# A change to a kernel

A Trainium2 kernel in Tile for eight cores. Each change is traced through the code before it is run; then its result is given, and at the end why.

## The reference

~~~python
import math
import jax, jax.numpy as jnp
from jax import lax
import numpy as np
D_MODEL = 1024
BATCH = 1
SEQ = 1024
DEPTH = 2
CHUNK = 64
N_A_LAYERS = DEPTH // 2
N_B_LAYERS = DEPTH - N_A_LAYERS
RET_HEADS = 8
RET_QK_DIM = D_MODEL // RET_HEADS
RET_V_DIM = 2 * RET_QK_DIM
RET_QK_WIDTH = RET_HEADS * RET_QK_DIM
RET_WIDTH = RET_HEADS * RET_V_DIM
RET_IN_WIDTH = 2 * RET_QK_WIDTH + 2 * RET_WIDTH
DIFF_HEADS = 8
DIFF_HEAD_DIM = D_MODEL // (2 * DIFF_HEADS)
DIFF_V_DIM = 2 * DIFF_HEAD_DIM
DIFF_QK_WIDTH = DIFF_HEADS * 2 * DIFF_HEAD_DIM
DIFF_WIDTH = DIFF_HEADS * DIFF_V_DIM
DIFF_IN_WIDTH = DIFF_QK_WIDTH + DIFF_WIDTH
KV_WIDTH = DIFF_QK_WIDTH + DIFF_WIDTH
ROPE_THETA = 10000.0
Q_BLOCK = 128
EPS = 1e-6
kernel_name = "yoco_retention_diffattn_sandwich"
def rmsnorm(x, g):
    xf = x.astype(jnp.float32)
    y = xf * lax.rsqrt(jnp.mean(xf * xf, axis=-1, keepdims=True) + EPS)
    return (y * g.astype(jnp.float32)).astype(x.dtype)
def rope(x):
    s, dim = x.shape[1], x.shape[-1]
    half = dim // 2
    inv = ROPE_THETA ** (-jnp.arange(half, dtype=jnp.float32) / half)
    ang = jnp.arange(s, dtype=jnp.float32)[:, None] * inv[None, :]
    shape = (1, s) + (1,) * (x.ndim - 3) + (half,)
    cos = jnp.cos(ang).reshape(shape)
    sin = jnp.sin(ang).reshape(shape)
    xf = x.astype(jnp.float32)
    x1, x2 = xf[..., :half], xf[..., half:]
    return jnp.concatenate([x1 * cos - x2 * sin, x1 * sin + x2 * cos], axis=-1).astype(x.dtype)
def retention(q, k, v):
    b, s, h, dk = q.shape
    dv = v.shape[-1]
    n = s // CHUNK
    log_gamma = jnp.log1p(-jnp.exp2(-5.0 - jnp.arange(h, dtype=jnp.float32)))
    pos = jnp.arange(CHUNK, dtype=jnp.float32)
    diff = pos[:, None] - pos[None, :]
    decay_mask = jnp.where(diff[None] >= 0,
                           jnp.exp(jnp.maximum(diff, 0.0)[None] * log_gamma[:, None, None]),
                           0.0)
    q_decay = jnp.exp((pos[None, :] + 1.0) * log_gamma[:, None])[:, :, None]
    k_decay = jnp.exp((CHUNK - 1.0 - pos[None, :]) * log_gamma[:, None])[:, :, None]
    chunk_decay = jnp.exp(CHUNK * log_gamma)[None, :, None, None]
    def to_chunks(t):
        return t.astype(jnp.float32).reshape(b, n, CHUNK, h, t.shape[-1]).transpose(1, 0, 3, 2, 4)
    qc = to_chunks(q)
    kc = to_chunks(k) * (dk ** -0.5)
    vc = to_chunks(v)
    scores = jnp.einsum('nbhid,nbhjd->nbhij', qc, kc) * decay_mask[None, None]
    intra = jnp.einsum('nbhij,nbhje->nbhie', scores, vc)
    def step(state, inp):
        q_i, k_i, v_i = inp
        inter = jnp.einsum('bhcd,bhde->bhce', q_i * q_decay, state)
        state = state * chunk_decay + jnp.einsum('bhcd,bhce->bhde', k_i * k_decay, v_i)
        return state, inter
    state0 = jnp.zeros((b, h, dk, dv), jnp.float32)
    _, inter = lax.scan(step, state0, (qc, kc, vc))
    o = (intra + inter).transpose(1, 0, 3, 2, 4).reshape(b, s, h, dv)
    mu = jnp.mean(o, axis=-1, keepdims=True)
    var = jnp.mean(jnp.square(o - mu), axis=-1, keepdims=True)
    return (o - mu) * lax.rsqrt(var + EPS)
def diff_attention(q, k, v, lam):
    b, s, h, _, dh = q.shape
    dv = v.shape[-1]
    nblk = s // Q_BLOCK
    scale = dh ** -0.5
    qb = q.reshape(b, nblk, Q_BLOCK, h, 2, dh).transpose(1, 0, 2, 3, 4, 5)
    kf = k.astype(jnp.float32)
    vf = v.astype(jnp.float32)
    key_chunk = jnp.arange(s) // CHUNK
    neg = jnp.finfo(jnp.float32).min
    def block(args):
        q_i, i = args
        q_chunk = (i * Q_BLOCK + jnp.arange(Q_BLOCK)) // CHUNK
        mask = key_chunk[None, :] <= q_chunk[:, None]
        sc = jnp.einsum('bqhtd,bkhtd->bhtqk', q_i.astype(jnp.float32), kf) * scale
        p = jax.nn.softmax(jnp.where(mask, sc, neg), axis=-1)
        w = p[:, :, 0] - lam * p[:, :, 1]
        return jnp.einsum('bhqk,bkhe->bqhe', w, vf)
    out = lax.map(block, (qb, jnp.arange(nblk)))
    return out.transpose(1, 0, 2, 3, 4).reshape(b, s, h, dv)
def setup_float32(seed: int = 0) -> dict:
    key = jax.random.key(0)
    ks = jax.random.split(key, 16)
    f32 = jnp.float32
    def nrm(k, shape, scale):
        return jax.random.normal(k, shape, f32) * scale
    return {
        "x": nrm(ks[0], (BATCH, SEQ, D_MODEL), 1.0),
        "pre_norm": 1.0 + nrm(ks[1], (DEPTH, D_MODEL), 0.02),
        "post_norm": 1.0 + nrm(ks[2], (DEPTH, D_MODEL), 0.02),
        "w_in_a": nrm(ks[3], (N_A_LAYERS, D_MODEL, RET_IN_WIDTH), D_MODEL ** -0.5),
        "w_out_a": nrm(ks[4], (N_A_LAYERS, RET_WIDTH, D_MODEL), RET_WIDTH ** -0.5),
        "kv_norm": 1.0 + nrm(ks[5], (D_MODEL,), 0.02),
        "w_kv": nrm(ks[6], (D_MODEL, KV_WIDTH), D_MODEL ** -0.5),
        "w_in_b": nrm(ks[7], (N_B_LAYERS, D_MODEL, DIFF_IN_WIDTH), D_MODEL ** -0.5),
        "lam_q1": nrm(ks[8], (N_B_LAYERS, DIFF_HEAD_DIM), 0.1),
        "lam_k1": nrm(ks[9], (N_B_LAYERS, DIFF_HEAD_DIM), 0.1),
        "lam_q2": nrm(ks[10], (N_B_LAYERS, DIFF_HEAD_DIM), 0.1),
        "lam_k2": nrm(ks[11], (N_B_LAYERS, DIFF_HEAD_DIM), 0.1),
        "sub_norm_b": 1.0 + nrm(ks[12], (N_B_LAYERS, DIFF_V_DIM), 0.02),
        "w_out_b": nrm(ks[13], (N_B_LAYERS, DIFF_WIDTH, D_MODEL), DIFF_WIDTH ** -0.5),
    }
def reference_float32(x, pre_norm, post_norm, w_in_a, w_out_a, kv_norm, w_kv, w_in_b,
              lam_q1, lam_k1, lam_q2, lam_k2, sub_norm_b, w_out_b):
    b, s, _ = x.shape
    k_shared = None
    v_shared = None
    for layer in range(DEPTH):
        h = rmsnorm(x, pre_norm[layer])
        if layer < N_A_LAYERS:
            proj = h @ w_in_a[layer]
            q = proj[..., :RET_QK_WIDTH].reshape(b, s, RET_HEADS, RET_QK_DIM)
            k = proj[..., RET_QK_WIDTH:2 * RET_QK_WIDTH].reshape(b, s, RET_HEADS, RET_QK_DIM)
            v = proj[..., 2 * RET_QK_WIDTH:2 * RET_QK_WIDTH + RET_WIDTH].reshape(b, s, RET_HEADS, RET_V_DIM)
            gate = proj[..., 2 * RET_QK_WIDTH + RET_WIDTH:]
            o = retention(rope(q), rope(k), v).reshape(b, s, RET_WIDTH)
            y = (o.astype(x.dtype) * jax.nn.silu(gate)) @ w_out_a[layer]
        else:
            j = layer - N_A_LAYERS
            if k_shared is None:
                kv = rmsnorm(x, kv_norm) @ w_kv
                k_shared = rope(kv[..., :DIFF_QK_WIDTH].reshape(b, s, DIFF_HEADS, 2, DIFF_HEAD_DIM))
                v_shared = kv[..., DIFF_QK_WIDTH:].reshape(b, s, DIFF_HEADS, DIFF_V_DIM)
            lambda_init = 0.8 - 0.6 * math.exp(-0.3 * layer)
            lam = (jnp.exp(jnp.sum(lam_q1[j].astype(jnp.float32) * lam_k1[j].astype(jnp.float32)))
                   - jnp.exp(jnp.sum(lam_q2[j].astype(jnp.float32) * lam_k2[j].astype(jnp.float32)))
                   + lambda_init)
            proj = h @ w_in_b[layer - N_A_LAYERS]
            q = rope(proj[..., :DIFF_QK_WIDTH].reshape(b, s, DIFF_HEADS, 2, DIFF_HEAD_DIM))
            gate = proj[..., DIFF_QK_WIDTH:]
            o = diff_attention(q, k_shared, v_shared, lam)
            o = rmsnorm(o, sub_norm_b[j]) * (1.0 - lambda_init)
            o = o.reshape(b, s, DIFF_WIDTH).astype(x.dtype)
            y = (o * jax.nn.silu(gate)) @ w_out_b[j]
        x = x + rmsnorm(y, post_norm[layer])
    return x
_drawn_inputs = setup_float32
def setup_float32(seed=0):
    import zlib
    import numpy as np
    out = dict(_drawn_inputs(seed))
    spreads = {}
    factors = {'kv_norm': 3.019, 'lam_k1': 8.0, 'lam_q2': 8.0, 'sub_norm_b': 5.363}
    for name, (base, spread) in spreads.items():
        noise = np.random.default_rng([zlib.crc32(name.encode()), seed]).standard_normal(out[name].shape)
        drawn = base * np.exp(spread * noise) if base else spread * noise
        out[name] = __import__('jax').numpy.asarray(drawn.astype(out[name].dtype))
    for name, factor in factors.items():
        out[name] = (out[name] * factor).astype(out[name].dtype)
    return out
def setup_inputs():
    return {k: jnp.asarray(v).astype(jnp.bfloat16) for k, v in setup_float32(0).items()}
def reference(**inputs):
    out = reference_float32(**{k: v.astype(jnp.float32) for k, v in inputs.items()})
    return jax.tree.map(lambda v: v.astype(jnp.bfloat16), out)
~~~

## The kernel

This version passes the check below.

~~~python
import math
import numpy as np
import concourse.bass as bass
from concourse import mybir
FP = mybir.dt.float32
BF = mybir.dt.bfloat16
ACT = mybir.ActivationFunctionType
ALU = mybir.AluOpType
AX = mybir.AxisListType
S = 1024
D = 1024
P = 128
NT = 8
EPS = 1e-6
LAMBDA_INIT = 0.8 - 0.6 * math.exp(-0.3)
NEG = -1.0e30
def input_shard_spec():
    return {}
def _tables():
    pos = np.arange(S, dtype=np.float32)
    out = []
    for half in (64, 32):
        inv = (10000.0 ** (-np.arange(half, dtype=np.float32) / half)).astype(np.float32)
        ang = pos[:, None] * inv[None, :]
        cs = np.stack([np.cos(ang), np.sin(ang)], axis=1)
        out.append(np.ascontiguousarray(cs.reshape(NT, P, 2, half).transpose(1, 0, 2, 3)).astype(np.float32))
    h = np.arange(8, dtype=np.float64)
    lg = np.log1p(-np.exp2(-5.0 - h))
    p = np.arange(S, dtype=np.float64) - 512.0
    dq = np.exp(p[None, :] * lg[:, None])
    dk = np.exp(-p[None, :] * lg[:, None]) * (128.0 ** -0.5)
    dec = np.stack([dq, dk], axis=-1).reshape(8, NT, P, 2).transpose(0, 2, 1, 3)
    out.append(np.ascontiguousarray(dec).astype(np.float32))
    return out
def kernel(tc, ins, outs):
    nc = tc.nc
    out = outs[0]
    x = ins["x"][0]
    w_in_a, w_out_a = ins["w_in_a"][0], ins["w_out_a"][0]
    w_kv, w_in_b, w_out_b = ins["w_kv"], ins["w_in_b"][0], ins["w_out_b"][0]
    groups = [list(range(8))]
    V, A, PE, G = nc.vector, nc.scalar, nc.tensor, nc.gpsimd
    csa_np, csb_np, dec_np = _tables()
    csa_d = nc.inline_tensor(csa_np.reshape(P, -1), name="csa_tab")
    csb_d = nc.inline_tensor(csb_np.reshape(P, -1), name="csb_tab")
    dec_d = nc.inline_tensor(dec_np.reshape(8 * P, -1), name="dec_tab")
    pid = nc.partition_id()
    from contextlib import ExitStack
    with ExitStack() as es:
        cp = es.enter_context(tc.sbuf_pool(name="const", bufs=1))
        wp = es.enter_context(tc.sbuf_pool(name="work", bufs=2))
        ps = es.enter_context(tc.psum_pool(name="ps", bufs=1))
        def big():
            return ps.tile([P, 1024], FP, name="big", tag="big", bufs=2)
        def tb():
            return ps.tile([P, 8, P], BF, name="tb", tag="tb", bufs=1)
        def mf(n):
            return ps.tile([P, n], FP, name="mf", tag="m", bufs=2)
        def mb(n):
            return ps.tile([P, n], BF, name="mb", tag="m", bufs=2)
        xt = [cp.tile([P, D], BF, name=f"x{t}") for t in range(NT)]
        wa = [cp.tile([P, 4, 768], BF, name=f"wa{g}") for g in range(2)]
        g0 = cp.tile([P, 8], BF, name="g0")
        nc.sync.dma_start(out=xt[0][:], in_=x[0:P])
        A.dma_start(out=g0[:], in_=ins["pre_norm"][0].rearrange("(k p) -> p k", p=P))
        def load_wa(g):
            rows = w_in_a[g * 512:(g + 1) * 512].rearrange("(k p) c -> p k c", p=P)
            for i, (o, base, n) in enumerate([(0, 0, 128), (128, 1024, 128), (256, 2048, 256), (512, 4096, 256)]):
                (nc.sync, A)[i % 2].dma_start(out=wa[g][:, :, o:o + n], in_=rows[:, :, bass.ds(pid * n + base, n)])
        load_wa(0)
        csa = cp.tile([P, NT, 2, 64], FP, name="csa")
        dec = cp.tile([P, NT, 2], FP, name="dec")
        A.dma_start(out=csa[:].rearrange("p a b c -> p (a b c)"), in_=csa_d[:, :])
        A.dma_start(out=dec[:].rearrange("p a b -> p (a b)"), in_=dec_d[bass.ds(pid * P, P), :])
        nc.sync.dma_start(out=xt[1][:], in_=x[P:2 * P])
        load_wa(1)
        for t in range(2, NT):
            nc.sync.dma_start(out=xt[t][:], in_=x[t * P:(t + 1) * P])
        xo = cp.tile([P, D], BF, name="xo")
        nc.sync.dma_start(out=xo[:], in_=x[bass.ds(pid * P, P), :])
        gp = [cp.tile([P, D], BF, name=f"gp{i}") for i in range(2)]
        nc.sync.dma_start(out=gp[0][:], in_=ins["post_norm"][0:1].to_broadcast([P, D]))
        woa = [cp.tile([P, 4, D], BF, name=f"woa{i}") for i in range(4)]
        for i in range(4):
            nc.sync.dma_start(out=woa[i][:], in_=w_out_a[i * 512:(i + 1) * 512].rearrange("(k p) c -> p k c", p=P))
        wb = cp.tile([P, 8, 512], BF, name="wb")
        for seg, (src, base) in enumerate([(w_in_b, 0), (w_kv, 0), (w_kv, 1024), (w_in_b, 1024)]):
            nc.sync.dma_start(
                out=wb[:, :, seg * P:(seg + 1) * P],
                in_=src.rearrange("(k p) c -> p k c", p=P)[:, :, bass.ds(pid * P + base, P)],
            )
        g1 = cp.tile([P, 8], BF, name="g1")
        gk = cp.tile([P, 8], BF, name="gk")
        nc.sync.dma_start(out=g1[:], in_=ins["pre_norm"][1].rearrange("(k p) -> p k", p=P))
        nc.sync.dma_start(out=gk[:], in_=ins["kv_norm"].rearrange("(k p) -> p k", p=P))
        gsb = cp.tile([P, 1], BF, name="gsb")
        nc.sync.dma_start(out=gsb[:], in_=ins["sub_norm_b"].rearrange("o p -> p o"))
        csb = cp.tile([P, NT, 2, 32], FP, name="csb")
        nc.sync.dma_start(out=csb[:].rearrange("p a b c -> p (a b c)"), in_=csb_d[:, :])
        lamv = cp.tile([P, 4, 64], BF, name="lamv")
        for i, n in enumerate(["lam_q1", "lam_k1", "lam_q2", "lam_k2"]):
            nc.sync.dma_start(out=lamv[:, i, :], in_=ins[n][0:1].to_broadcast([P, 64]))
        nc.sync.dma_start(out=gp[1][:], in_=ins["post_norm"][1:2].to_broadcast([P, D]))
        wob = [cp.tile([P, 4, D], BF, name=f"wob{i}") for i in range(2)]
        for i in range(2):
            nc.sync.dma_start(out=wob[i][:], in_=w_out_b[i * 512:(i + 1) * 512].rearrange("(k p) c -> p k c", p=P))
        ident = cp.tile([P, P], BF, name="ident")
        G.memset(ident[:], 1.0)
        G.affine_select(out=ident[:], in_=ident[:], compare_op=ALU.is_equal, fill=0.0, base=0,
                        pattern=[[-1, P]], channel_multiplier=1)
        cmask = cp.tile([P, P], BF, name="cmask")
        G.memset(cmask[:], 1.0)
        G.affine_select(out=cmask[:], in_=cmask[:], compare_op=ALU.is_ge, fill=0.0, base=0,
                        pattern=[[1, P]], channel_multiplier=-1)
        mhalf = cp.tile([P, 1], FP, name="mhalf")
        G.memset(mhalf[:], -0.5)
        mrow = cp.tile([1, P], BF, name="mrow")
        G.memset(mrow[:, 0:64], NEG)
        G.memset(mrow[:, 64:128], 0.0)
        orow = cp.tile([1, 64], BF, name="orow")
        G.memset(orow[:], 1.0)
        def rsqrt_from(dst, ss, n, tag):
            ms = wp.tile([P, 1], FP, name="ms", tag=tag)
            V.tensor_scalar(ms[:], ss, 1.0 / n, EPS, ALU.mult, ALU.add)
            G.tensor_tensor(dst, ms[:], mhalf[:], ALU.pow)
        was = wa
        g0f = cp.tile([P, 8], FP, name="g0f")
        V.tensor_copy(g0f[:], g0[:])
        for g in range(2):
            for j in range(4):
                k = 4 * g + j
                junk = wp.tile([P, 256], BF, name="junk", tag="junk")
                sm = wp.tile([P, 1], FP, name="sm", tag="sm")
                A.activation(junk[:], wa[g][:, j, 256:512], ACT.Copy, accum_out=sm[:])
                mn = wp.tile([P, 1], FP, name="mn", tag="mn")
                V.tensor_scalar_mul(mn[:], sm[:], 1.0 / 256)
                V.tensor_scalar(was[g][:, j, 256:512], wa[g][:, j, 256:512], mn[:], g0f[:, k:k + 1],
                                ALU.subtract, ALU.mult)
                V.tensor_scalar_mul(was[g][:, j, 0:256], wa[g][:, j, 0:256], g0f[:, k:k + 1])
                V.tensor_scalar_mul(was[g][:, j, 512:768], wa[g][:, j, 512:768], g0f[:, k:k + 1])
        oT = cp.tile([P, 8, 2, P], BF, name="oT")
        oTr = cp.tile([P, 8, 2, P], BF, name="oTr")
        x1T = cp.tile([P, 8, P], BF, name="x1T")
        x1Ta = cp.tile([P, 8, 8, P], BF, name="x1Ta")
        r1 = cp.tile([P, 1], FP, name="r1")
        r1a = cp.tile([P, 8, 1], FP, name="r1a")
        snd2 = cp.tile([P, 8, P], BF, name="snd2")
        rcv2 = cp.tile([P, 8, P], BF, name="rcv2")
        x2 = cp.tile([P, D], BF, name="x2")
        x2a = cp.tile([P, 8, D], BF, name="x2a")
        state = ps.tile([P, 256], FP, name="state", tag="st", bufs=1)
        cc = es.enter_context(tc.collective(
            replica_groups=groups,
            shared_outs=[oTr[:], x1Ta[:], r1a[:], rcv2[:], x2a[:]], sems=8))
        for t in range(NT):
            xT = wp.tile([P, 8, P], BF, name="xT", tag="xT")
            pt = tb()
            for k in range(8):
                PE.transpose(pt[:, k, :], xt[t][:, k * P:(k + 1) * P], ident[:])
            V.tensor_copy(xT[:, 0:4, :], pt[:, 0:4, :])
            A.copy(xT[:, 4:8, :], pt[:, 4:8, :])
            ss = wp.tile([P, 1], FP, name="ssx", tag="ssx")
            sq = wp.tile([P, D], BF, name="sqx", tag="sqx")
            A.activation(sq[:], xt[t][:], ACT.Square, accum_out=ss[:])
            rs = wp.tile([P, 1], FP, name="rsx", tag="rsx")
            rsqrt_from(rs[:], ss[:], D, "msx")
            rd = wp.tile([P, 2], FP, name="rd", tag="rd")
            V.tensor_scalar_mul(rd[:], dec[:, t, :], rs[:])
            pj = big()
            for k in range(8):
                wk = was[k // 4][:, k % 4, :]
                PE.matmul(pj[:, 0:512], xT[:, k, :], wk[:, 0:512], start=(k == 0), stop=(k == 7))
                PE.matmul(pj[:, 512:768], xT[:, k, :], wk[:, 512:768], start=(k == 0), stop=(k == 7))
            t1 = wp.tile([P, 2, 2, 64], FP, name="t1", tag="t1")
            u = wp.tile([P, 2, 2, 64], FP, name="u", tag="u")
            for i in range(2):
                src = pj[:, i * P:(i + 1) * P].rearrange("p (h c) -> p h c", h=2)
                V.scalar_tensor_tensor(t1[:, i], src, rd[:, i:i + 1],
                                       csa[:, t, 0:1, :].to_broadcast([P, 2, 64]), ALU.mult, ALU.mult)
                V.scalar_tensor_tensor(u[:, i], src, rd[:, i:i + 1],
                                       csa[:, t, 1:2, :].to_broadcast([P, 2, 64]), ALU.mult, ALU.mult)
            qk = wp.tile([P, 2, 2, 64], BF, name="qk", tag="qk")
            V.tensor_tensor(qk[:, :, 0, :], t1[:, :, 0, :], u[:, :, 1, :], ALU.subtract)
            V.tensor_tensor(qk[:, :, 1, :], t1[:, :, 1, :], u[:, :, 0, :], ALU.add)
            v = wp.tile([P, 256], BF, name="v", tag="v")
            A.activation(v[:], pj[:, 256:512], ACT.Copy, scale=rs[:])
            sg = wp.tile([P, 256], BF, name="sg", tag="sg")
            A.activation(sg[:], pj[:, 512:768], ACT.Silu, scale=rs[:])
            pq = mb(256)
            for i in range(2):
                PE.transpose(pq[:, i * P:(i + 1) * P], qk[:, i].rearrange("p h c -> p (h c)"), ident[:])
            qkT = wp.tile([P, 2, P], BF, name="qkT", tag="qkT")
            V.tensor_copy(qkT[:].rearrange("p a b -> p (a b)"), pq[:])
            psc = mf(P)
            PE.matmul(psc[:], qkT[:, 1, :], qkT[:, 0, :], start=True, stop=True)
            sT = wp.tile([P, P], BF, name="sT", tag="sT")
            V.tensor_tensor(sT[:], psc[:], cmask[:], ALU.mult)
            po = mf(256)
            if t > 0:
                PE.matmul(po[:], qkT[:, 0, :], st_bf[:], start=True, stop=False)
            PE.matmul(po[:], sT[:], v[:], start=(t == 0), stop=True)
            if t < NT - 1:
                PE.matmul(state[:], qk[:, 1].rearrange("p h c -> p (h c)"), v[:], start=(t == 0), stop=True,
                          skip_group_check=True)
                st_bf = wp.tile([P, 256], BF, name="st_bf", tag="st_bf")
                A.copy(st_bf[:], state[:])
            so = wp.tile([P, 1], FP, name="so", tag="so")
            sqo = wp.tile([P, 256], BF, name="sqo", tag="sqo")
            A.activation(sqo[:], po[:], ACT.Square, accum_out=so[:])
            ro = wp.tile([P, 1], FP, name="ro", tag="ro")
            rsqrt_from(ro[:], so[:], 256, "mso")
            og = wp.tile([P, 256], BF, name="og", tag="og")
            V.scalar_tensor_tensor(og[:], po[:], ro[:], sg[:], ALU.mult, ALU.mult)
            pot = mb(256)
            for i in range(2):
                PE.transpose(pot[:, i * P:(i + 1) * P], og[:, i * P:(i + 1) * P], ident[:])
            V.tensor_copy(oT[:, t].rearrange("p a b -> p (a b)"), pot[:])
        g1f = cp.tile([P, 8], FP, name="g1f")
        V.tensor_copy(g1f[:], g1[:])
        gkf = cp.tile([P, 8], FP, name="gkf")
        V.tensor_copy(gkf[:], gk[:])
        g1q = cp.tile([P, 8], FP, name="g1q")
        V.tensor_scalar_mul(g1q[:], g1[:], 0.125)
        for k in range(8):
            G.tensor_scalar_mul(wb[:, k, 0:128], wb[:, k, 0:128], g1q[:, k:k + 1])
            G.tensor_scalar_mul(wb[:, k, 128:384], wb[:, k, 128:384], gkf[:, k:k + 1])
            G.tensor_scalar_mul(wb[:, k, 384:512], wb[:, k, 384:512], g1f[:, k:k + 1])
        gsf = cp.tile([P, 1], FP, name="gsf")
        V.tensor_scalar_mul(gsf[:], gsb[:], 1.0 - LAMBDA_INIT)
        cc.remote_dma_broadcast_einops(
            oTr[:].rearrange("p r h c -> p r (h c)"), oT[:].rearrange("p s h c -> p s (h c)"),
            remote_sem=cc.sems[0], rearrange="R p S f -> S p R f")
        cc.wait_inc(cc.sems[0], 16, acquire=[oTr[:]])
        def out_proj(lhs, rhs, nk, gpost, resid, dst):
            y = big()
            ss2 = wp.tile([P, 2], FP, name="ss2", tag="ss2")
            gy = wp.tile([P, D], FP, name="gy", tag="gy", bufs=1)
            for h in range(2):
                sl = slice(h * 512, (h + 1) * 512)
                for k in range(nk):
                    PE.matmul(y[:, sl], lhs(k), rhs(k)[:, sl], start=(k == 0), stop=(k == nk - 1))
                sq = wp.tile([P, 512], BF, name="sqy", tag="sqy")
                A.activation(sq[:], y[:, sl], ACT.Square, accum_out=ss2[:, h:h + 1])
                V.tensor_tensor(gy[:, sl], y[:, sl], gpost[:, sl], ALU.mult)
            ssum = wp.tile([P, 1], FP, name="ssum", tag="ssum")
            V.tensor_add(ssum[:], ss2[:, 0:1], ss2[:, 1:2])
            ry = wp.tile([P, 1], FP, name="ry", tag="ry")
            rsqrt_from(ry[:], ssum[:], D, "msy")
            for h in range(2):
                sl = slice(h * 512, (h + 1) * 512)
                V.scalar_tensor_tensor(dst[:, sl], gy[:, sl], ry[:], resid[:, sl], ALU.mult, ALU.add)
            return gy, ry
        x1b = cp.tile([P, D], BF, name="x1b")
        gy1, ry1 = out_proj(lambda k: oTr[:, k // 2, k % 2, :], lambda k: woa[k // 4][:, k % 4, :], 16,
                            gp[0], xo, x1b)
        x1f = cp.tile([P, D], FP, name="x1f")
        pt = tb()
        for j in range(4):
            for k in (2 * j, 2 * j + 1):
                PE.transpose(pt[:, k, :], x1b[:, k * P:(k + 1) * P], ident[:])
            if j % 2 == 0:
                V.tensor_copy(x1T[:, 2 * j:2 * j + 2, :], pt[:, 2 * j:2 * j + 2, :])
            else:
                A.copy(x1T[:, 2 * j:2 * j + 2, :], pt[:, 2 * j:2 * j + 2, :])
            cc.remote_dma_broadcast_einops(
                x1Ta[:, :, 2 * j:2 * j + 2, :].rearrange("p r k c -> p r (k c)"),
                x1T[:, 2 * j:2 * j + 2, :].rearrange("p k c -> p (k c)"),
                remote_sem=cc.sems[1 + j], repeat="R p f -> S p R f")
        ss1 = wp.tile([P, 1], FP, name="ss1", tag="ss1")
        sq1 = wp.tile([P, D], BF, name="sq1", tag="sqx")
        A.activation(sq1[:], x1b[:], ACT.Square, accum_out=ss1[:])
        rsqrt_from(r1[:], ss1[:], D, "ms1")
        cc.remote_dma_broadcast_einops(r1a[:], r1[:], remote_sem=cc.sems[5], repeat="R p f -> S p R f")
        for j in range(4):
            cc.wait_inc(cc.sems[1 + j], 16, acquire=[x1Ta[:, :, 2 * j:2 * j + 2, :]])
        cc.wait_inc(cc.sems[5], 16, acquire=[r1a[:]])
        V.scalar_tensor_tensor(x1f[:], gy1[:], ry1[:], xo[:], ALU.mult, ALU.add)
        lp = wp.tile([P, 2], FP, name="lp", tag="lp")
        lj = wp.tile([P, 2, 64], FP, name="lj", tag="lj")
        V.tensor_tensor(lj[:], lamv[:].rearrange("p (a b) c -> p a b c", b=2)[:, :, 0, :],
                        lamv[:].rearrange("p (a b) c -> p a b c", b=2)[:, :, 1, :], ALU.mult)
        V.reduce_sum(lp[:], lj[:], axis=AX.X)
        le = wp.tile([P, 2], FP, name="le", tag="le")
        A.activation(le[:], lp[:], ACT.Exp)
        nlam = cp.tile([P, 1], FP, name="nlam")
        V.tensor_sub(nlam[:], le[:, 1:2], le[:, 0:1])
        V.tensor_scalar_add(nlam[:], nlam[:], -LAMBDA_INIT)
        r1h = cp.tile([P, 8], FP, name="r1h")
        V.tensor_scalar_mul(r1h[:], r1a[:, :, 0], 0.5)
        qT = cp.tile([P, NT, P], BF, name="qT")
        kT = cp.tile([P, NT * P], BF, name="kT")
        vb = cp.tile([P, NT, P], BF, name="vb")
        gs = cp.tile([P, NT, P], BF, name="gs")
        def b_evac(t, pj):
            r = r1a[:, t, :]
            t1 = wp.tile([P, 8, 32], FP, name="t1b", tag="t1")
            u = wp.tile([P, 8, 32], FP, name="ub", tag="u")
            src = pj[:, 0:256].rearrange("p (g c) -> p g c", g=8)
            V.scalar_tensor_tensor(t1[:], src, r, csb[:, t, 0:1, :].to_broadcast([P, 8, 32]), ALU.mult, ALU.mult)
            V.scalar_tensor_tensor(u[:], src, r, csb[:, t, 1:2, :].to_broadcast([P, 8, 32]), ALU.mult, ALU.mult)
            qk = wp.tile([P, 4, 2, 32], BF, name="qkb", tag="qk")
            t1v = t1[:].rearrange("p (g h) c -> p g h c", h=2)
            uv = u[:].rearrange("p (g h) c -> p g h c", h=2)
            V.tensor_tensor(qk[:, :, 0, :], t1v[:, :, 0, :], uv[:, :, 1, :], ALU.subtract)
            V.tensor_tensor(qk[:, :, 1, :], t1v[:, :, 1, :], uv[:, :, 0, :], ALU.add)
            A.activation(vb[:, t, :], pj[:, 256:384], ACT.Copy, scale=r)
            th = wp.tile([P, P], FP, name="th", tag="th")
            A.activation(th[:], pj[:, 384:512], ACT.Tanh, scale=r1h[:, t:t + 1])
            V.scalar_tensor_tensor(gs[:, t, :], th[:], 1.0, pj[:, 384:512], ALU.add, ALU.mult)
            pq = mb(256)
            for i in range(2):
                PE.transpose(pq[:, i * P:(i + 1) * P], qk[:, 2 * i:2 * i + 2].rearrange("p g h c -> p (g h c)"), ident[:])
            V.tensor_copy(qT[:, t, :], pq[:, 0:P])
            A.copy(kT[:, t * P:(t + 1) * P], pq[:, P:2 * P])
        def attn(t):
            n = (t + 1) * P
            e, sm = [], []
            for c in range(2):
                lo, hi = 64 * c, 64 * c + 64
                sc = big()
                for n0 in range(0, n, 512):
                    n1 = min(n, n0 + 512)
                    PE.matmul(sc[:, n0:n1], qT[lo:hi, t, :], kT[lo:hi, n0:n1], start=True, stop=True)
                PE.matmul(sc[:, n - 64:n], mrow[:], orow[:], start=False, stop=True, skip_group_check=True)
                nm = wp.tile([P, 1], FP, name="nm", tag=f"nm{c}")
                V.tensor_reduce(nm[:], sc[:, 0:n], AX.X, ALU.max, negate=True)
                ec = wp.tile([P, S], BF, name="ec", tag=f"e{c}")
                s_ = wp.tile([P, 1], FP, name="s_", tag=f"s{c}")
                A.activation(ec[:, 0:n], sc[:, 0:n], ACT.Exp, bias=nm[:], accum_out=s_[:])
                e.append(ec)
                sm.append(s_)
            rc = wp.tile([P, 2], FP, name="rc", tag="rc")
            V.reciprocal(rc[:, 0:1], sm[0][:])
            V.reciprocal(rc[:, 1:2], sm[1][:])
            ratio = wp.tile([P, 1], FP, name="ratio", tag="ratio")
            V.scalar_tensor_tensor(ratio[:], sm[0][:], nlam[:], rc[:, 1:2], ALU.mult, ALU.mult)
            w = wp.tile([P, S], BF, name="w", tag="w")
            V.scalar_tensor_tensor(w[:, 0:n], e[1][:, 0:n], ratio[:], e[0][:, 0:n], ALU.mult, ALU.add)
            pt = tb()
            for b in range(t + 1):
                PE.transpose(pt[:, b, :], w[:, b * P:(b + 1) * P], ident[:])
            wT = wp.tile([P, 8, P], BF, name="wT", tag="xT")
            hb = (t + 1) // 2
            if hb:
                V.tensor_copy(wT[:, 0:hb, :], pt[:, 0:hb, :])
            A.copy(wT[:, hb:t + 1, :], pt[:, hb:t + 1, :])
            po = mf(P)
            for b in range(t + 1):
                PE.matmul(po[:], wT[:, b, :], vb[:, b, :], start=(b == 0), stop=(b == t))
            so = wp.tile([P, 1], FP, name="sob", tag="so")
            sqo = wp.tile([P, P], BF, name="sqob", tag="sqo")
            A.activation(sqo[:], po[:], ACT.Square, scale=rc[:, 0:1], accum_out=so[:])
            ro = wp.tile([P, 1], FP, name="rob", tag="ro")
            rsqrt_from(ro[:], so[:], P, "mso")
            f1 = wp.tile([P, 1], FP, name="f1", tag="f1")
            V.scalar_tensor_tensor(f1[:], ro[:], rc[:, 0:1], r1h[:, t:t + 1], ALU.mult, ALU.mult)
            og = wp.tile([P, P], BF, name="ogb", tag="og")
            V.scalar_tensor_tensor(og[:], po[:], f1[:], gs[:, t, :], ALU.mult, ALU.mult)
            pot = mb(P)
            PE.transpose(pot[:], og[:], ident[:])
            V.tensor_scalar_mul(snd2[:, t, :], pot[:], gsf[:])
        pjs = [big() for _ in range(2)]
        for k in range(8):
            for t in range(4):
                PE.matmul(pjs[t // 2][:, (t % 2) * 512:(t % 2 + 1) * 512], x1Ta[:, t, k, :], wb[:, k, :],
                          start=(k == 0), stop=(k == 7))
        for t in range(4):
            b_evac(t, pjs[t // 2][:, (t % 2) * 512:(t % 2 + 1) * 512])
        for t in range(4, 8):
            pj = ps.tile([P, 512], FP, name="pjb", tag="st", bufs=1)
            for k in range(8):
                PE.matmul(pj[:], x1Ta[:, t, k, :], wb[:, k, :], start=(k == 0), stop=(k == 7))
            b_evac(t, pj[:])
            attn(t - 4)
        for t in range(4, 8):
            attn(t)
        cc.remote_dma_broadcast_einops(rcv2[:], snd2[:], remote_sem=cc.sems[6], rearrange="R p S f -> S p R f")
        cc.wait_inc(cc.sems[6], 16, acquire=[rcv2[:]])
        out_proj(lambda k: rcv2[:, k, :], lambda k: wob[k // 4][:, k % 4, :], 8, gp[1], x1f, x2)
        cc.remote_dma_broadcast_einops(x2a[:], x2[:], remote_sem=cc.sems[7], repeat="R p f -> S p R f")
        cc.wait_inc(cc.sems[7], 16, acquire=[x2a[:]])
        ov = out[0].rearrange("(r p) f -> p r f", r=8)
        nc.sync.dma_start(out=ov[:, 0:4], in_=x2a[:, 0:4])
        A.dma_start(out=ov[:, 4:8], in_=x2a[:, 4:8])
~~~

## The check

Each version is built for the chip and then run in the instruction-level simulator with its race detector on. The run must end, and the outputs must be finite and agree with the reference within bounds. A version can fail by a data race, a semaphore race, a deadlock, NaN or inf, wrong values, a read of memory that it has not written, or a refusal by the build. The simulator fills memory that was never written with NaN and refuses most reads of bytes that still belong to an earlier tile. Tile gives a tile its slot at its first write; tiles of one tag take their slots in the order in which the code first writes them, while other ready work may be reordered; a deadlock over slots is found when the kernel is built. The race detector takes semaphore waits and drains, with what follows from them, as order. Queue order serves between TensorE's matmuls and transposes, except in the row-tile case below; on another engine it does not order a compute instruction's write after an earlier compute instruction's read, whatever the distance. It also counts as data races, when nothing orders them, two engines on one PSUM bank and 32-partition quadrant, reads included; two matmuls from different row tiles of one tiling mode into one bank and quadrant; and two Pool instructions in which different Q7 cores both read or both write the same 16 partitions, the cores being counted from each operand's start partition. A wait on an engine's compute instruction covers its earlier compute instructions. Most reads of SBUF or PSUM bytes last written under another tensor's name are refused, padding included.

## Change 1, to the kernel above

~~~diff
--- before.py
+++ after.py
@@ -50,14 +50,12 @@
         cp = es.enter_context(tc.sbuf_pool(name="const", bufs=1))
         wp = es.enter_context(tc.sbuf_pool(name="work", bufs=2))
         ps = es.enter_context(tc.psum_pool(name="ps", bufs=1))
-        def big():
-            return ps.tile([P, 1024], FP, name="big", tag="big", bufs=2)
-        def tb():
-            return ps.tile([P, 8, P], BF, name="tb", tag="tb", bufs=1)
-        def mf(n):
-            return ps.tile([P, n], FP, name="mf", tag="m", bufs=2)
-        def mb(n):
-            return ps.tile([P, n], BF, name="mb", tag="m", bufs=2)
+        def s1():
+            return ps.tile([P, 512], FP, name="s1", tag="s1", bufs=2)
+        def s2(n=512, dt=FP):
+            return ps.tile([P, n], dt, name="s2", tag="s2", bufs=3)
+        def mt(n, dt):
+            return ps.tile([P, n], dt, name="mt", tag="m", bufs=2)
         xt = [cp.tile([P, D], BF, name=f"x{t}") for t in range(NT)]
         wa = [cp.tile([P, 4, 768], BF, name=f"wa{g}") for g in range(2)]
         g0 = cp.tile([P, 8], BF, name="g0")
@@ -65,15 +63,15 @@
         A.dma_start(out=g0[:], in_=ins["pre_norm"][0].rearrange("(k p) -> p k", p=P))
         def load_wa(g):
             rows = w_in_a[g * 512:(g + 1) * 512].rearrange("(k p) c -> p k c", p=P)
-            for i, (o, base, n) in enumerate([(0, 0, 128), (128, 1024, 128), (256, 2048, 256), (512, 4096, 256)]):
-                (nc.sync, A)[i % 2].dma_start(out=wa[g][:, :, o:o + n], in_=rows[:, :, bass.ds(pid * n + base, n)])
+            for i, (o, base, n) in enumerate([(0, 0, 128), (512, 2048, 256), (128, 1024, 128), (256, 4096, 256)]):
+                nc.sync.dma_start(out=wa[g][:, :, o:o + n], in_=rows[:, :, bass.ds(pid * n + base, n)])
         load_wa(0)
         csa = cp.tile([P, NT, 2, 64], FP, name="csa")
         dec = cp.tile([P, NT, 2], FP, name="dec")
-        A.dma_start(out=csa[:].rearrange("p a b c -> p (a b c)"), in_=csa_d[:, :])
-        A.dma_start(out=dec[:].rearrange("p a b -> p (a b)"), in_=dec_d[bass.ds(pid * P, P), :])
         nc.sync.dma_start(out=xt[1][:], in_=x[P:2 * P])
         load_wa(1)
+        nc.sync.dma_start(out=dec[:].rearrange("p a b -> p (a b)"), in_=dec_d[bass.ds(pid * P, P), :])
+        nc.sync.dma_start(out=csa[:].rearrange("p a b c -> p (a b c)"), in_=csa_d[:, :])
         for t in range(2, NT):
             nc.sync.dma_start(out=xt[t][:], in_=x[t * P:(t + 1) * P])
         xo = cp.tile([P, D], BF, name="xo")
@@ -114,16 +112,19 @@
                         pattern=[[1, P]], channel_multiplier=-1)
         mhalf = cp.tile([P, 1], FP, name="mhalf")
         G.memset(mhalf[:], -0.5)
-        mrow = cp.tile([1, P], BF, name="mrow")
-        G.memset(mrow[:, 0:64], NEG)
-        G.memset(mrow[:, 64:128], 0.0)
-        orow = cp.tile([1, 64], BF, name="orow")
-        G.memset(orow[:], 1.0)
+        ones = cp.tile([P, P], BF, name="ones")
+        G.memset(ones[:], 1.0)
+        mq = cp.tile([P, P], BF, name="mq")
+        mk = cp.tile([P, P], BF, name="mk")
+        G.memset(mq[:], 0.0)
+        G.memset(mk[:], 0.0)
+        for r in (0, 64):
+            G.memset(mq[r:r + 1, 0:64], NEG)
+            G.memset(mk[r:r + 1, 64:128], NEG)
         def rsqrt_from(dst, ss, n, tag):
             ms = wp.tile([P, 1], FP, name="ms", tag=tag)
             V.tensor_scalar(ms[:], ss, 1.0 / n, EPS, ALU.mult, ALU.add)
             G.tensor_tensor(dst, ms[:], mhalf[:], ALU.pow)
-        was = wa
         g0f = cp.tile([P, 8], FP, name="g0f")
         V.tensor_copy(g0f[:], g0[:])
         for g in range(2):
@@ -131,13 +132,12 @@
                 k = 4 * g + j
                 junk = wp.tile([P, 256], BF, name="junk", tag="junk")
                 sm = wp.tile([P, 1], FP, name="sm", tag="sm")
-                A.activation(junk[:], wa[g][:, j, 256:512], ACT.Copy, accum_out=sm[:])
+                A.activation(junk[:], wa[g][:, j, 512:768], ACT.Copy, accum_out=sm[:])
                 mn = wp.tile([P, 1], FP, name="mn", tag="mn")
                 V.tensor_scalar_mul(mn[:], sm[:], 1.0 / 256)
-                V.tensor_scalar(was[g][:, j, 256:512], wa[g][:, j, 256:512], mn[:], g0f[:, k:k + 1],
+                V.tensor_scalar_mul(wa[g][:, j, 0:512], wa[g][:, j, 0:512], g0f[:, k:k + 1])
+                V.tensor_scalar(wa[g][:, j, 512:768], wa[g][:, j, 512:768], mn[:], g0f[:, k:k + 1],
                                 ALU.subtract, ALU.mult)
-                V.tensor_scalar_mul(was[g][:, j, 0:256], wa[g][:, j, 0:256], g0f[:, k:k + 1])
-                V.tensor_scalar_mul(was[g][:, j, 512:768], wa[g][:, j, 512:768], g0f[:, k:k + 1])
         oT = cp.tile([P, 8, 2, P], BF, name="oT")
         oTr = cp.tile([P, 8, 2, P], BF, name="oTr")
         x1T = cp.tile([P, 8, P], BF, name="x1T")
@@ -148,13 +148,13 @@
         rcv2 = cp.tile([P, 8, P], BF, name="rcv2")
         x2 = cp.tile([P, D], BF, name="x2")
         x2a = cp.tile([P, 8, D], BF, name="x2a")
-        state = ps.tile([P, 256], FP, name="state", tag="st", bufs=1)
+        state = ps.tile([P, 256], FP, name="state", tag="pj", bufs=1)
         cc = es.enter_context(tc.collective(
             replica_groups=groups,
             shared_outs=[oTr[:], x1Ta[:], r1a[:], rcv2[:], x2a[:]], sems=8))
         for t in range(NT):
             xT = wp.tile([P, 8, P], BF, name="xT", tag="xT")
-            pt = tb()
+            pt = s2(1024, BF).rearrange("p (k c) -> p k c", k=8)
             for k in range(8):
                 PE.transpose(pt[:, k, :], xt[t][:, k * P:(k + 1) * P], ident[:])
             V.tensor_copy(xT[:, 0:4, :], pt[:, 0:4, :])
@@ -166,11 +166,12 @@
             rsqrt_from(rs[:], ss[:], D, "msx")
             rd = wp.tile([P, 2], FP, name="rd", tag="rd")
             V.tensor_scalar_mul(rd[:], dec[:, t, :], rs[:])
-            pj = big()
+            pj = s1()
+            pv = s2(256)
             for k in range(8):
-                wk = was[k // 4][:, k % 4, :]
-                PE.matmul(pj[:, 0:512], xT[:, k, :], wk[:, 0:512], start=(k == 0), stop=(k == 7))
-                PE.matmul(pj[:, 512:768], xT[:, k, :], wk[:, 512:768], start=(k == 0), stop=(k == 7))
+                wk = wa[k // 4][:, k % 4, :]
+                PE.matmul(pj[:], xT[:, k, :], wk[:, 0:512], start=(k == 0), stop=(k == 7))
+                PE.matmul(pv[:], xT[:, k, :], wk[:, 512:768], start=(k == 0), stop=(k == 7))
             t1 = wp.tile([P, 2, 2, 64], FP, name="t1", tag="t1")
             u = wp.tile([P, 2, 2, 64], FP, name="u", tag="u")
             for i in range(2):
@@ -180,22 +181,22 @@
                 V.scalar_tensor_tensor(u[:, i], src, rd[:, i:i + 1],
                                        csa[:, t, 1:2, :].to_broadcast([P, 2, 64]), ALU.mult, ALU.mult)
             qk = wp.tile([P, 2, 2, 64], BF, name="qk", tag="qk")
-            V.tensor_tensor(qk[:, :, 0, :], t1[:, :, 0, :], u[:, :, 1, :], ALU.subtract)
-            V.tensor_tensor(qk[:, :, 1, :], t1[:, :, 1, :], u[:, :, 0, :], ALU.add)
+            G.tensor_tensor(qk[:, :, 0, :], t1[:, :, 0, :], u[:, :, 1, :], ALU.subtract)
+            G.tensor_tensor(qk[:, :, 1, :], t1[:, :, 1, :], u[:, :, 0, :], ALU.add)
             v = wp.tile([P, 256], BF, name="v", tag="v")
-            A.activation(v[:], pj[:, 256:512], ACT.Copy, scale=rs[:])
+            A.activation(v[:], pv[:], ACT.Copy, scale=rs[:])
             sg = wp.tile([P, 256], BF, name="sg", tag="sg")
-            A.activation(sg[:], pj[:, 512:768], ACT.Silu, scale=rs[:])
-            pq = mb(256)
+            A.activation(sg[:], pj[:, 256:512], ACT.Silu, scale=rs[:])
+            pq = mt(256, BF)
             for i in range(2):
                 PE.transpose(pq[:, i * P:(i + 1) * P], qk[:, i].rearrange("p h c -> p (h c)"), ident[:])
             qkT = wp.tile([P, 2, P], BF, name="qkT", tag="qkT")
             V.tensor_copy(qkT[:].rearrange("p a b -> p (a b)"), pq[:])
-            psc = mf(P)
+            psc = mt(P, FP)
             PE.matmul(psc[:], qkT[:, 1, :], qkT[:, 0, :], start=True, stop=True)
             sT = wp.tile([P, P], BF, name="sT", tag="sT")
             V.tensor_tensor(sT[:], psc[:], cmask[:], ALU.mult)
-            po = mf(256)
+            po = mt(256, FP)
             if t > 0:
                 PE.matmul(po[:], qkT[:, 0, :], st_bf[:], start=True, stop=False)
             PE.matmul(po[:], sT[:], v[:], start=(t == 0), stop=True)
@@ -211,7 +212,7 @@
             rsqrt_from(ro[:], so[:], 256, "mso")
             og = wp.tile([P, 256], BF, name="og", tag="og")
             V.scalar_tensor_tensor(og[:], po[:], ro[:], sg[:], ALU.mult, ALU.mult)
-            pot = mb(256)
+            pot = mt(256, BF)
             for i in range(2):
                 PE.transpose(pot[:, i * P:(i + 1) * P], og[:, i * P:(i + 1) * P], ident[:])
             V.tensor_copy(oT[:, t].rearrange("p a b -> p (a b)"), pot[:])
@@ -222,9 +223,9 @@
         g1q = cp.tile([P, 8], FP, name="g1q")
         V.tensor_scalar_mul(g1q[:], g1[:], 0.125)
         for k in range(8):
-            G.tensor_scalar_mul(wb[:, k, 0:128], wb[:, k, 0:128], g1q[:, k:k + 1])
-            G.tensor_scalar_mul(wb[:, k, 128:384], wb[:, k, 128:384], gkf[:, k:k + 1])
-            G.tensor_scalar_mul(wb[:, k, 384:512], wb[:, k, 384:512], g1f[:, k:k + 1])
+            V.tensor_scalar_mul(wb[:, k, 0:128], wb[:, k, 0:128], g1q[:, k:k + 1])
+            V.tensor_scalar_mul(wb[:, k, 128:384], wb[:, k, 128:384], gkf[:, k:k + 1])
+            V.tensor_scalar_mul(wb[:, k, 384:512], wb[:, k, 384:512], g1f[:, k:k + 1])
         gsf = cp.tile([P, 1], FP, name="gsf")
         V.tensor_scalar_mul(gsf[:], gsb[:], 1.0 - LAMBDA_INIT)
         cc.remote_dma_broadcast_einops(
@@ -232,16 +233,17 @@
             remote_sem=cc.sems[0], rearrange="R p S f -> S p R f")
         cc.wait_inc(cc.sems[0], 16, acquire=[oTr[:]])
         def out_proj(lhs, rhs, nk, gpost, resid, dst):
-            y = big()
+            ys = [s1(), s1()]
             ss2 = wp.tile([P, 2], FP, name="ss2", tag="ss2")
             gy = wp.tile([P, D], FP, name="gy", tag="gy", bufs=1)
             for h in range(2):
                 sl = slice(h * 512, (h + 1) * 512)
+                y = ys[h]
                 for k in range(nk):
-                    PE.matmul(y[:, sl], lhs(k), rhs(k)[:, sl], start=(k == 0), stop=(k == nk - 1))
+                    PE.matmul(y[:], lhs(k), rhs(k)[:, sl], start=(k == 0), stop=(k == nk - 1))
                 sq = wp.tile([P, 512], BF, name="sqy", tag="sqy")
-                A.activation(sq[:], y[:, sl], ACT.Square, accum_out=ss2[:, h:h + 1])
-                V.tensor_tensor(gy[:, sl], y[:, sl], gpost[:, sl], ALU.mult)
+                A.activation(sq[:], y[:], ACT.Square, accum_out=ss2[:, h:h + 1])
+                V.tensor_tensor(gy[:, sl], y[:], gpost[:, sl], ALU.mult)
             ssum = wp.tile([P, 1], FP, name="ssum", tag="ssum")
             V.tensor_add(ssum[:], ss2[:, 0:1], ss2[:, 1:2])
             ry = wp.tile([P, 1], FP, name="ry", tag="ry")
@@ -254,7 +256,7 @@
         gy1, ry1 = out_proj(lambda k: oTr[:, k // 2, k % 2, :], lambda k: woa[k // 4][:, k % 4, :], 16,
                             gp[0], xo, x1b)
         x1f = cp.tile([P, D], FP, name="x1f")
-        pt = tb()
+        pt = s2(1024, BF).rearrange("p (k c) -> p k c", k=8)
         for j in range(4):
             for k in (2 * j, 2 * j + 1):
                 PE.transpose(pt[:, k, :], x1b[:, k * P:(k + 1) * P], ident[:])
@@ -287,9 +289,15 @@
         V.tensor_scalar_add(nlam[:], nlam[:], -LAMBDA_INIT)
         r1h = cp.tile([P, 8], FP, name="r1h")
         V.tensor_scalar_mul(r1h[:], r1a[:, :, 0], 0.5)
-        qT = cp.tile([P, NT, P], BF, name="qT")
-        kT = cp.tile([P, NT * P], BF, name="kT")
-        vb = cp.tile([P, NT, P], BF, name="vb")
+        fb = cp.tile([P, 8], FP, name="fb")
+        V.tensor_tensor(fb[:], r1h[:], r1h[:], ALU.mult)
+        V.reciprocal(fb[:], fb[:])
+        fa = cp.tile([P, 8], FP, name="fa")
+        V.tensor_scalar_mul(fa[:], fb[:], 1.0 / P)
+        V.tensor_scalar_mul(fb[:], fb[:], EPS)
+        qkT = cp.tile([P, NT, 2, P], BF, name="qkTb")
+        v1 = cp.tile([P, NT, 132], BF, name="v1")
+        G.memset(v1[:, :, 128:129], 1.0)
         gs = cp.tile([P, NT, P], BF, name="gs")
         def b_evac(t, pj):
             r = r1a[:, t, :]
@@ -301,73 +309,86 @@
             qk = wp.tile([P, 4, 2, 32], BF, name="qkb", tag="qk")
             t1v = t1[:].rearrange("p (g h) c -> p g h c", h=2)
             uv = u[:].rearrange("p (g h) c -> p g h c", h=2)
-            V.tensor_tensor(qk[:, :, 0, :], t1v[:, :, 0, :], uv[:, :, 1, :], ALU.subtract)
-            V.tensor_tensor(qk[:, :, 1, :], t1v[:, :, 1, :], uv[:, :, 0, :], ALU.add)
-            A.activation(vb[:, t, :], pj[:, 256:384], ACT.Copy, scale=r)
+            G.tensor_tensor(qk[:, :, 0, :], t1v[:, :, 0, :], uv[:, :, 1, :], ALU.subtract)
+            G.tensor_tensor(qk[:, :, 1, :], t1v[:, :, 1, :], uv[:, :, 0, :], ALU.add)
+            A.activation(v1[:, t, 0:P], pj[:, 256:384], ACT.Copy, scale=r)
             th = wp.tile([P, P], FP, name="th", tag="th")
             A.activation(th[:], pj[:, 384:512], ACT.Tanh, scale=r1h[:, t:t + 1])
             V.scalar_tensor_tensor(gs[:, t, :], th[:], 1.0, pj[:, 384:512], ALU.add, ALU.mult)
-            pq = mb(256)
+            pq = mt(256, BF)
             for i in range(2):
                 PE.transpose(pq[:, i * P:(i + 1) * P], qk[:, 2 * i:2 * i + 2].rearrange("p g h c -> p (g h c)"), ident[:])
-            V.tensor_copy(qT[:, t, :], pq[:, 0:P])
-            A.copy(kT[:, t * P:(t + 1) * P], pq[:, P:2 * P])
+            A.copy(qkT[:, t].rearrange("p a c -> p (a c)"), pq[:])
         def attn(t):
-            n = (t + 1) * P
-            e, sm = [], []
+            nb = t + 1
+            halves = [(b0, min(nb, b0 + 4)) for b0 in range(0, nb, 4)]
+            nm = wp.tile([P, 2, 2], FP, name="nm", tag="nm")
+            for hi_, (b0, b1) in enumerate(halves):
+                sc = [s1(), s1()]
+                last = b1 == nb
+                for c in range(2):
+                    PE.matmul(sc[c][:, 0:(b1 - b0) * P], qkT[64 * c:64 * c + 64, t, 0, :],
+                              qkT[64 * c:64 * c + 64, b0:b1, 1, :], start=True, stop=True)
+                if last:
+                    for c in range(2):
+                        PE.matmul(sc[c][:, (b1 - b0) * P - 64:(b1 - b0) * P], mq[64 * c:64 * c + 64, :],
+                                  ones[64 * c:64 * c + 64, 0:64], start=False, stop=True, skip_group_check=True)
+                for c in range(2):
+                    V.tensor_reduce(nm[:, c, hi_:hi_ + 1], sc[c][:, 0:(b1 - b0) * P], AX.X, ALU.max, negate=True)
+            if len(halves) == 2:
+                V.tensor_tensor(nm[:, :, 0], nm[:, :, 0], nm[:, :, 1], ALU.min)
+            dg = wp.tile([P, 2, P], BF, name="dg", tag="dg")
             for c in range(2):
-                lo, hi = 64 * c, 64 * c + 64
-                sc = big()
-                for n0 in range(0, n, 512):
-                    n1 = min(n, n0 + 512)
-                    PE.matmul(sc[:, n0:n1], qT[lo:hi, t, :], kT[lo:hi, n0:n1], start=True, stop=True)
-                PE.matmul(sc[:, n - 64:n], mrow[:], orow[:], start=False, stop=True, skip_group_check=True)
-                nm = wp.tile([P, 1], FP, name="nm", tag=f"nm{c}")
-                V.tensor_reduce(nm[:], sc[:, 0:n], AX.X, ALU.max, negate=True)
-                ec = wp.tile([P, S], BF, name="ec", tag=f"e{c}")
-                s_ = wp.tile([P, 1], FP, name="s_", tag=f"s{c}")
-                A.activation(ec[:, 0:n], sc[:, 0:n], ACT.Exp, bias=nm[:], accum_out=s_[:])
-                e.append(ec)
-                sm.append(s_)
+                G.tensor_scalar_mul(dg[:, c, :], ident[:], nm[:, c, 0:1])
+            pT = wp.tile([P, 2, 8, P], BF, name="pT", tag="pT")
+            for b0, b1 in halves:
+                st = [s2(), s2()]
+                n = (b1 - b0) * P
+                for b in range(b0, b1):
+                    for c in range(2):
+                        PE.matmul(st[c][:, (b - b0) * P:(b - b0 + 1) * P], qkT[64 * c:64 * c + 64, b, 1, :],
+                                  qkT[64 * c:64 * c + 64, t, 0, :], start=(b == b0), stop=False, skip_group_check=True)
+                if b1 == nb:
+                    for c in range(2):
+                        PE.matmul(st[c][:, n - P:n - 64], mk[64 * c:64 * c + 64, :],
+                                  ones[64 * c:64 * c + 64, 0:64], start=False, stop=False, skip_group_check=True)
+                for c in range(2):
+                    PE.matmul(st[c][:, 0:n], ones[:], dg[:, c:c + 1, :].to_broadcast([P, b1 - b0, P]),
+                              start=False, stop=True, skip_group_check=True)
+                for c in range(2):
+                    A.activation(pT[:, c, b0:b1, :].rearrange("p b q -> p (b q)"), st[c][:, 0:n], ACT.Exp)
+            po = mt(264, FP).rearrange("p (c e) -> p c e", c=2)
+            for c in range(2):
+                for b in range(nb):
+                    PE.matmul(po[:, c, 0:129], pT[:, c, b, :], v1[:, b, 0:129], start=(b == 0), stop=(b == t))
             rc = wp.tile([P, 2], FP, name="rc", tag="rc")
-            V.reciprocal(rc[:, 0:1], sm[0][:])
-            V.reciprocal(rc[:, 1:2], sm[1][:])
-            ratio = wp.tile([P, 1], FP, name="ratio", tag="ratio")
-            V.scalar_tensor_tensor(ratio[:], sm[0][:], nlam[:], rc[:, 1:2], ALU.mult, ALU.mult)
-            w = wp.tile([P, S], BF, name="w", tag="w")
-            V.scalar_tensor_tensor(w[:, 0:n], e[1][:, 0:n], ratio[:], e[0][:, 0:n], ALU.mult, ALU.add)
-            pt = tb()
-            for b in range(t + 1):
-                PE.transpose(pt[:, b, :], w[:, b * P:(b + 1) * P], ident[:])
-            wT = wp.tile([P, 8, P], BF, name="wT", tag="xT")
-            hb = (t + 1) // 2
-            if hb:
-                V.tensor_copy(wT[:, 0:hb, :], pt[:, 0:hb, :])
-            A.copy(wT[:, hb:t + 1, :], pt[:, hb:t + 1, :])
-            po = mf(P)
-            for b in range(t + 1):
-                PE.matmul(po[:], wT[:, b, :], vb[:, b, :], start=(b == 0), stop=(b == t))
+            V.reciprocal(rc[:], po[:, :, 128])
+            nr = wp.tile([P, 1], FP, name="nr", tag="nr")
+            V.tensor_tensor(nr[:], rc[:, 1:2], nlam[:], ALU.mult)
+            oa = wp.tile([P, P], FP, name="oa", tag="oa")
+            A.activation(oa[:], po[:, 0, 0:P], ACT.Copy, scale=rc[:, 0:1])
+            o = wp.tile([P, P], FP, name="o", tag="o")
+            V.scalar_tensor_tensor(o[:], po[:, 1, 0:P], nr[:], oa[:], ALU.mult, ALU.add)
             so = wp.tile([P, 1], FP, name="sob", tag="so")
             sqo = wp.tile([P, P], BF, name="sqob", tag="sqo")
-            A.activation(sqo[:], po[:], ACT.Square, scale=rc[:, 0:1], accum_out=so[:])
+            A.activation(sqo[:], o[:], ACT.Square, accum_out=so[:])
+            ms = wp.tile([P, 1], FP, name="msb", tag="msb")
+            V.tensor_scalar(ms[:], so[:], fa[:, t:t + 1], fb[:, t:t + 1], ALU.mult, ALU.add)
             ro = wp.tile([P, 1], FP, name="rob", tag="ro")
-            rsqrt_from(ro[:], so[:], P, "mso")
-            f1 = wp.tile([P, 1], FP, name="f1", tag="f1")
-            V.scalar_tensor_tensor(f1[:], ro[:], rc[:, 0:1], r1h[:, t:t + 1], ALU.mult, ALU.mult)
+            G.tensor_tensor(ro[:], ms[:], mhalf[:], ALU.pow)
             og = wp.tile([P, P], BF, name="ogb", tag="og")
-            V.scalar_tensor_tensor(og[:], po[:], f1[:], gs[:, t, :], ALU.mult, ALU.mult)
-            pot = mb(P)
+            V.scalar_tensor_tensor(og[:], o[:], ro[:], gs[:, t, :], ALU.mult, ALU.mult)
+            pot = mt(P, BF)
             PE.transpose(pot[:], og[:], ident[:])
             V.tensor_scalar_mul(snd2[:, t, :], pot[:], gsf[:])
-        pjs = [big() for _ in range(2)]
+        pjs = [s1(), s1(), s2(), s2()]
         for k in range(8):
             for t in range(4):
-                PE.matmul(pjs[t // 2][:, (t % 2) * 512:(t % 2 + 1) * 512], x1Ta[:, t, k, :], wb[:, k, :],
-                          start=(k == 0), stop=(k == 7))
+                PE.matmul(pjs[t][:], x1Ta[:, t, k, :], wb[:, k, :], start=(k == 0), stop=(k == 7))
         for t in range(4):
-            b_evac(t, pjs[t // 2][:, (t % 2) * 512:(t % 2 + 1) * 512])
+            b_evac(t, pjs[t][:])
         for t in range(4, 8):
-            pj = ps.tile([P, 512], FP, name="pjb", tag="st", bufs=1)
+            pj = ps.tile([P, 512], FP, name="pjb", tag="pj", bufs=1)
             for k in range(8):
                 PE.matmul(pj[:], x1Ta[:, t, k, :], wb[:, k, :], start=(k == 0), stop=(k == 7))
             b_evac(t, pj[:])
~~~

### Trace

1. Hunks in order.
- PSUM helpers: tags `s1` (2), `s2` (3), `m` (2) and `pj` (1) replace `big`, `tb`, `m` and `st`.
- Loads: `wa` columns become q, k, gate, v; all on sync; `csa` and `dec` move later.
- Masks: `mrow`/`orow` become `ones`, `mq`, `mk`, with memsets on rows 0 and 64.
- Weight scaling: the mean is taken over 512:768, and 0:512 is scaled at once.
- Phase A: `pt` in `s2`, `pj` in `s1`, `pv` in `s2`; rope combine on Pool.
- `wb` scaling moves from Pool to Vector.
- `out_proj`: two `s1` tiles; `x1T` transposes use `s2`.
- New `fa`, `fb`, `qkTb`, `v1`; `b_evac` writes `qkT` and `v1`.
- `attn`: scores twice (for the max, and transposed for exp), denominators from a ones column. `pjs` split into four tiles.

2. PSUM space. Each tile is at most 2 KiB per partition: 512 fp32, 1024 bf16 or 264 fp32. The tags take 2 + 3 + 2 + 1 = 8 banks, exactly what PSUM has.

3. Column order. `(512, 2048, 256)` puts v at 512:768 and `(256, 4096, 256)` puts the gate at 256:512. The centring uses 512:768, Silu reads `pj[:, 256:512]`, and `v` comes from `pv`. These agree with the reference.

4. Slots. In phase A first writes go `pt`, `pj`, `pv`, and each is evacuated by instructions that need nothing later in its own tag. For t=0 in `attn`, `sc` takes both `s1` slots, is reduced, and two `s2` slots follow. For t=7 the second `sc` pair waits on the Vector reduces of the first, and one tile of the second `st` pair waits on an Exp of the first, whose matmuls are all earlier on PE. `po` and `pot` use two `m` slots in sequence. `state` is last read at t=6, before the first `pjb`. No cycle appears.

5. Do the K=64 matmuls collide as row tiles? c=0 uses rows 0:64 into `sc[0]`/`st[0]`; c=1 uses rows 64:128 into `sc[1]`/`st[1]`. The banks differ. The `mq`/`mk` matmuls keep the same row tile per bank. The `ones` matmul has K=128, a different tiling mode, so the stated rule does not name that pair. Slot reuse waits for Vector or Scalar evacuation.

6. Written bits in `st`. At t=7, second half, b=4 has `start=True` and clears the whole bank's bits; b=5, 6, 7 with `start=False` find clear bits and overwrite, as the Trainium skill's PSUM page states. The mask and `ones` matmuls then add on set bits. In `po`, c=1 with b=0 clears bits after the c=0 group is finished; the c=0 data stay. Columns 0:129 and 132:261 lie in one bank.

7. Mask and shift. `mq` row 0 or 64 holds NEG at q 0:64, added to the last 64 key columns. `mk` holds NEG at keys 64:128, added at columns n-128:n-64, the first 64 queries of block t. Both are the chunk mask. `dg` holds the negated max in bf16; numerator and denominator share the rounded shift, so it cancels.

8. Normalisation. `fa` = 1/(128·r1h²) and `fb` = EPS/r1h², so the power -0.5 gives r1h times the rsqrt; the gate factor 0.5·r is inside. `v1[:, :, 128:129]` is set to 1.0 before the product, and columns 129:132 are never read. `nm[:, :, 1]` is read only with two halves. Values agree.

9. Operands. Pool's rope combine, `dg` and `ro` use SBUF only. Each Vector instruction has one PSUM tensor; pointer scalars are fp32. Moving operands such as `qkT[..., b0:b1, 1, :]` are 3-D against a 2-D output of equal count, and `.rearrange` is called on a tile without `[:]`; whether the builder accepts these is not shown. The SBUF change is small: `pT` replaces the two `e` tags and `w`.

10. Pool memsets at row 64. The queue holds `G.memset(mq[:], 0.0)`, `G.memset(mk[:], 0.0)`, then for r=0 `mq[0:1]` and `mk[0:1]`, then for r=64 `G.memset(mq[r:r + 1, 0:64], NEG)` and the same for `mk`. The check counts cores from each operand's start partition: for the r=64 memsets core 0 writes the group 64..79. For the full-height memsets core 4 writes that group. Is each such pair ordered?

11. Backward first. `mk[0:1]` overlaps `mk[:]`, so Tile tracks a write-after-write dependency. If it waits on the `mk[:]` memset, that wait stands before the r=64 memsets and covers everything earlier. That side can close.

12. Forward. The next Pool compute instruction is the power in `rsqrt_from` for t=0: `G.tensor_tensor(dst, ms[:], mhalf[:], ALU.pow)`, writing `rs` on partitions 0..127, with core 4 on 64..79. Its inputs are `ms` from Vector and `mhalf`. `ms` comes from the Square of `xt[0]`, which has no edge from `mk`. `mhalf` was set before `mq`, so a wait on it does not cover `mk[64:65]`. The transposes wait at most for `ident`, earlier still. Readers of `mq` and `mk` are PE in `attn`, far later.

13. So the row-64 memset of `mk` (core 0) and the first power (core 4) both write partitions 64..79. The bytes are disjoint, so Tile's byte dependencies add no edge. The skill's GPSIMD page says consecutive Pool instructions are no barrier between the Q7 cores. The check's rule names the 16 partitions, not the same bytes, and counts read pairs too, so disjoint bytes do not close it. The parent had no Pool operand starting above partition 0.

14. Remaining Pool work (`dg`, `v1` memset, rope combines) starts at partition 0, so cores agree among themselves.

15. Weighing. Arithmetic, banks, row tiles and slots close. What stays open is the Pool pair of steps 12 and 13, on every schedule that keeps the written order; its doubt is whether the detector demands overlapping bytes. Builder acceptance of the matmul shapes is a smaller doubt. Forecast: a data race between the row-64 memset and a later full-height Pool write.

Verdict before the run: it fails with a data race (chance of passing: 40 in 100).

### Result

The version passed the check.

## Why change 1 passed

A near version gave wrong values:

~~~text
AssertionError: relative error 5.702789e-01 > 2e-2
assert 0.5702788834862011 < 0.02
~~~

From that version to this one:

~~~diff
--- before.py
+++ after.py
@@ -348,5 +348,5 @@
                     for c in range(2):
                         PE.matmul(st[c][:, (b - b0) * P:(b - b0 + 1) * P], qkT[64 * c:64 * c + 64, b, 1, :],
-                                  qkT[64 * c:64 * c + 64, t, 0, :], start=True, stop=False, skip_group_check=True)
+                                  qkT[64 * c:64 * c + 64, t, 0, :], start=(b == b0), stop=False, skip_group_check=True)
                 if b1 == nb:
                     for c in range(2):
~~~

The place most easily broken is the score bank `st[c]`, where up to four blocks share one 2 KiB bank and the shift is added afterwards by `PE.matmul(st[c][:, 0:n], ones[:], ...)` with `start=False`.

The deciding rule is on the Trainium skill's PSUM page: a starting matmul clears the written bits of its whole bank in the quadrants it writes, keeps the data, and a later non-starting matmul overwrites wherever the bit is clear. With `start=(b == b0)`, only the first block clears. Later blocks find clear bits and overwrite, every bit of columns `0:n` ends set, and the mask and shift matmuls add.

The near version had `start=True` on every block. At t=7, block 3 cleared the bits of blocks 0 to 2, and block 7 those of 4 to 6; the shift then replaced those scores by the negated maximum, so `ACT.Exp` gave one value for each query throughout them. Only the last block of each half kept its scores, the masked columns of block t among them. That yields finite wrong numbers, as `relative error 5.702789e-01 > 2e-2` reports. Halves with a single block, such as t=0, escape.

The trace in hindsight. Step 6 traced the deciding place and closed it correctly. The forecast fell on step 13: "The check's rule names the 16 partitions, not the same bytes ... so disjoint bytes do not close it." That was assumed: the row-64 memset of `mk` and the first power into `rs` write different tensors, and the printed rule does not say whether the bytes must also be shared. The run shows only that nothing was reported. It does not say whether that is from disjoint bytes or from an order that the printed lines leave unseen.

The pair that does share bytes is `G.memset(mq[:], 0.0)` with `G.memset(mq[r:r + 1, 0:64], NEG)` at r=64, and likewise for `mk`: cores 4 and 0 on partition 64. It needs a wait, which falls to Tile's tracking of overlapping writes; step 11 said only "can close".

Step 5 left the 128-row `ones` matmul after the 64-row tiles on the absence of a rule. It passed the simulator; on a chip, not run.

To carry over. When several blocks share one PSUM bank and a later matmul adds across all of them, check that only the first block issued there starts the group. For Pool operands with different start partitions, check whether a wait orders the pair and whether the bytes overlap; this run does not show that disjoint bytes alone clear it.
